# A change to a kernel

A Trainium2 kernel in raw Bass. Each change is traced through the code before it is run; then its result is given, and at the end why.

## The inputs

From the reference program:

~~~python
D_MODEL = 1024
BATCH = 1
SEQ = 512
DEPTH = 1
DEC_BATCH = 8
DEC_SEQ = 8
PAST_LEN = 1024
PAGE_SIZE = 128
HEAD_DIM = 64
N_HEADS = D_MODEL // (2 * HEAD_DIM)
N_KV_HEADS = N_HEADS // 2
KV_GROUP = N_HEADS // N_KV_HEADS
ATTN_WIDTH = N_HEADS * HEAD_DIM
KV_WIDTH = N_KV_HEADS * HEAD_DIM
N_IDX_HEADS = 8
IDX_DIM = 64
TOPK_MAX = 256
Q_BLOCK = 128
ROPE_THETA = 10000.0
POOL_WINDOWS = (2, 4, 8, 16)
N_POOL_GROUPS = len(POOL_WINDOWS)
POOL_WIDTH = D_MODEL // 2
POOL_GROUP = POOL_WIDTH // N_POOL_GROUPS
POOL_HIST = max(POOL_WINDOWS) - 1
N_GROUPS = 4
EXPERTS_PER_GROUP = 8
N_EXPERTS = N_GROUPS * EXPERTS_PER_GROUP
TOP_K = 2
D_EXPERT = D_MODEL // 2
MOE_BLOCK = 128
RMS_EPS = 1e-6
SEGMENTS = (ATTN_WIDTH, KV_WIDTH, KV_WIDTH, N_IDX_HEADS * IDX_DIM, IDX_DIM, N_IDX_HEADS,
            POOL_WIDTH, D_MODEL, D_MODEL)
PROJ_WIDTH = sum(SEGMENTS)
kernel_name = 'dsa_pool_gated_hmoe_step'
~~~

The reference program's inputs, by name, type and shape:

~~~text
x_prompt: float32 [1, 512, 1024]
x_sample: float32 [8, 8, 1024]
cache_k: float32 [1, 80, 128, 4, 64]
cache_v: float32 [1, 80, 128, 4, 64]
cache_idx_k: float32 [1, 80, 128, 64]
state_pool: float32 [1, 8, 15, 512]
page_table: int32 [8, 8]
attn_norm_g: float32 [1, 1024]
w_in: float32 [1, 1024, 4168]
w_pool: float32 [1, 4, 128, 128]
pool_scale: float32 [1, 512]
w_branch_attn: float32 [1, 512, 1024]
w_branch_pool: float32 [1, 512, 1024]
w_out: float32 [1, 1024, 1024]
ffn_norm_g: float32 [1, 1024]
w_router_group: float32 [1, 1024, 4]
b_router_group: float32 [1, 4]
w_router_expert: float32 [1, 1024, 32]
b_router_expert: float32 [1, 32]
w_exp_gate: float32 [1, 32, 1024, 512]
w_exp_up: float32 [1, 32, 1024, 512]
w_exp_down: float32 [1, 32, 512, 1024]
final_norm_g: float32 [1024]
~~~

## The kernel

This version passes the check below. Parts that the changes do not touch are left out, as marked.

~~~python
import numpy as np
from contextlib import ExitStack
import concourse.bass as bass
from concourse import mybir
F32 = mybir.dt.float32
BF16 = mybir.dt.bfloat16
I32 = mybir.dt.int32
ALU = mybir.AluOpType
ACT = mybir.ActivationFunctionType
AX = mybir.AxisListType.X
P = 128
D = 1024
KD = D // P
# ... lines 14 to 22 left out
TILES = 5
# ... lines 24 to 29 left out
UW = D // 2
EG, EPG = 4, 8
NE = EG * EPG
DE = D // 2
KE = DE // P
CAP = 64
MAXB = -(-NT // CAP)
NB = MAXB - 1
FIRST = NE * CAP
SLOTS = NE * CAP * MAXB
# ... lines 40 to 53 left out
def constants():
# ... lines 55 to 65 left out
    cur, prev, first, new, hist = [], [], [], [], []
    for w in WINDOWS:
# ... lines 68 to 70 left out
        first.append(inside / np.minimum(t_out + 1, w) - (t_in == t_out))
# ... lines 72 to 77 left out
    for name, m in (("bandcur", cur), ("bandprev", prev), ("bandfirst", first),
                    ("bandnew", new), ("bandhist", hist)):
        parts[name] = np.concatenate(m, axis=1)
    parts["newcausal"] = np.where(np.arange(DS)[None, :] <= t_in % DS, 0.0, -NEG)
# ... lines 82 to 87 left out
    parts["causal"] = np.where(t_out <= t_in, 0.0, -NEG)
# ... lines 89 to 93 left out
    parts["iota"] = np.tile(np.arange(max(NE, CAP)), (P, 1))
    parts["base"] = np.tile(np.arange(NE) * CAP, (P, 1))
    parts["jump"] = np.tile(FIRST - CAP + np.arange(NE) * (NB - 1) * CAP, (P, 1))
    parts["tok"] = np.arange(TILES)[None, :] * P + t_in
    parts["rowx"] = np.where(parts["tok"] < NT, 2 * parts["tok"] - ABSENT, 0)
    parts["lift"] = ABSENT + t_in // CAP
    parts["half"] = t_in // CAP
    parts["rowy"] = 2 * (np.arange(NE)[None, :] * CAP + t_in % CAP) + t_in // CAP
# ... lines 102 to 104 left out
    parts["last"] = odd * (CAP - 1) / P
    where, at = {}, 0
    for name, a in parts.items():
        where[name] = (at, a.shape[1])
        at += a.shape[1]
    return where, np.concatenate([np.asarray(a, np.float32) for a in parts.values()], axis=1)
def program(nc, consts, where, x_prompt, x_sample, cache_k, cache_v, cache_idx_k, state_pool, page_table,
            attn_norm_g, w_in, w_pool, pool_scale, w_branch_attn, w_branch_pool, w_out, ffn_norm_g,
            w_router_group, b_router_group, w_router_expert, b_router_expert,
            w_exp_gate, w_exp_up, w_exp_down, final_norm_g,
# ... lines 115 to 132 left out
    with ctx:
        AW = 53200
        arena = ctx.enter_context(nc.sbuf_tensor("arena", [P, AW], F32))
# ... lines 136 to 140 left out
        def at(off, *dims, rows=P):
            n = int(np.prod(dims))
            assert off + n <= AW, (off, dims)
            v = arena[0:rows, off:off + n]
            if len(dims) == 2:
                return v.rearrange("p (a b) -> p a b", b=dims[1])
            if len(dims) == 3:
                return v.rearrange("p (a b c) -> p a b c", b=dims[1], c=dims[2])
            return v
        def const(name, rows=P):
            o, n = where[name]
            return arena[0:rows, o:o + n]
        def bank(b, n=512, rows=slice(0, P), at0=0):
            return psum[rows, b * 512 + at0:b * 512 + at0 + n]
        cst_w = sum(n for _, n in where.values())
        XNT = 4160
        ATT = XNT + KD * NT
# ... lines 158 to 161 left out
        assert cst_w <= XNT - 80
        xnT = at(XNT, KD, NT)
        attnT = at(ATT, 4, NT)
        poT = at(POT, 4, NT)
        zrow = at(AW - 512, 512)
        wqi = at(ATT, KD, QIW)
        ring = [at(RING + s * SLOT, KD, 512) for s in range(2)]
        stats = at(XNT - 64, 64)
        grow = at(SMALL, P, rows=20)
# ... lines 171 to 175 left out
        ss3, rt3, rstd3 = stats[:, 50:55], stats[:, 55:60], stats[:, 20:25]
# ... lines 177 to 184 left out
        w2T = at(o, NS, rows=NI); o += NS
        expand_b = arena[0:NS, o:o + 256].bitcast(BF16); o += 256
        cols = at(o, 40); o += 40
        KIR = o
# ... lines 189 to 216 left out
        assert PR >= ZA and o <= ZB - 2 * NT
        o = PR
        sc_s = at(QZ + 4 * SEQ, LS, rows=NS)
        worked = at(QZ + 4 * SEQ + LS, LS, rows=NS)
        ties = at(PR + 4096, LS, rows=NS)
        assert QZ + 4 * SEQ + 2 * LS <= PR and PR + 4096 + LS <= ZB and 4 * SEQ + LS <= 4096
# ... lines 223 to 225 left out
        assert o <= ZB
        o = ZB
        xin = [at(ZB + i * D, D) for i in range(TILES)]
# ... lines 229 to 234 left out
        squares = at(o, D)
        diag = [at(o + D + s * P, P) for s in range(2)]
# ... lines 237 to 240 left out
        assert o <= AW - 512
# ... lines 242 to 244 left out
        vnew = at(KIR, DB, 256, rows=DS)
        BANDS, GAR = where["bandcur"][0], KIR + 2048
        assert where["causal"][0] >= BANDS + 4 * NT and GAR + 4 * NT <= MP
        sgA = [at(BANDS + k * NT, NT) for k in range(4)] + [at(GAR + k * NT, NT) for k in range(4)]
        gb_raw = [at(ZB - 2 * NT + k * NT, NT) for k in range(2)] + [at(MP, NT)] + [at(QZ + k * NT, NT) for k in range(4)]
        assert NT <= 5 * P
        pgi = arena[0:DB, XNT - 80:XNT - 80 + NPAGE].bitcast(I32)
        pgw = at(SMALL + P, P, rows=DB)
        gidx = at(XNT - 72, 8).bitcast(I32)
        dT = attnT
        rmax, nmax, esum, rsum = (cols[:, 4 * j:4 * j + 4] for j in range(4))
        smax, snmax, ssum, srec = (cols[:, 25 + j:26 + j] for j in range(4))
        o = SMALL
        SG = o
        sgB = [at(o + k * NT, NT) for k in range(KD)]
        assert SG + KD * NT <= GAR
        o = GAR + 4 * NT
        W0 = max(o, SG + 7000); o = W0 + 12288
        W2D = o
# ... lines 264 to 273 stand in the diff
        dest = arena[:, o:o + 2 * TILES].bitcast(I32).rearrange("p (k t) -> p k t", t=TILES); o += 2 * TILES
        toki = arena[:, o:o + TILES].bitcast(I32); o += TILES
        lastb = at(o, NE // 2).bitcast(BF16); o += NE // 2
# ... lines 277 to 283 stand in the diff
        signed = at(o, TILES, NE); o += TILES * NE
        assert o <= SG + 128 + 5 * D + 512
        W1 = SMALL - 12288
        assert W1 - D >= XNT + 4096 and SG + 128 + 5 * D <= GAR
        wg2 = at(XNT, KD, DE)
        o = SG + 128
        xs2 = [at(o, D), at(W1 - D, D)]
        xn2 = [at(o + D + s * D, D) for s in range(2)]
        xn2T = [at(o + 3 * D + s * D, KD, P) for s in range(2)]
        wu2 = [at(BANDS, 4, DE), at(GAR, 4, DE)]
# ... lines 294 to 306 stand in the diff
        syid = [arena[:, o + s:o + s + 1].bitcast(I32) for s in range(2)]; o += 2
        rowx, rowy = at(o, NE), at(o + NE, NE); o += 2 * NE
        oslot = arena[:, o:o + 1].bitcast(I32); o += 1
        orow = at(o, 1); o += 1
        assert o <= GAR
        wg = [at(b, KD, DE) for b in (W0, W1)]
        wu = [at(b + 4096, KD, DE) for b in (W0, W1)]
        wd = [at(b, KE, D) for b in (W0 + 8192, W1 + 8192, W2D)]
        wgu = [at(b, 2, KD * DE) for b in (W0, W1)]
        zeros = at(W1, 8 * D)
        YZ = (SLOTS - FIRST) // (8 * P)
        yg = [[at(W0 + (TILES * k + i) * D, D) for k in range(2)] for i in range(TILES)]
        yout = [at(W1 + i * D, D) for i in range(TILES)]
        xn2_d = nc.dram_tensor("xn2_d", (2 * NT, D // 2), F32, kind="Internal").ap()
        tab_d = nc.dram_tensor("tab_d", (SLOTS, 1), I32, kind="Internal").ap()
        y_d = nc.dram_tensor("y_d", (SLOTS, D), F32, kind="Internal").ap()
        y_halves = y_d.rearrange("r (h n) -> (r h) n", h=2)
        ident = const("ident")
        tab3 = {n: const(n).rearrange("p (t c) -> p t c", c=HALF) for n in ("cos", "nsin", "sin")}
        band = {n: const(n).rearrange("p (g c) -> p g c", g=NG)
                for n in ("bandcur", "bandprev", "bandfirst", "bandnew", "bandhist")}
        dmask = const("dmask").rearrange("p (b c) -> p b c", c=NS)
        expand_f = const("expand", NS)
        S = {n: sem(n) for n in ("""
            const_in tab_in const2_in page_in pg_wide gain_in gain_t wqi_in hist_in wpool_in vnew_in late_in st_ready
            gi_ready sq_done rt_done dg_ready xt_done xn_ready
            jp je ki_roped rope_done tp te qs_zero wr_zero
            wi_done wl_ready is_done rl_ready acc_done ss_done ss_relu sw_done acc_ev
            ki_out v_out u_out fill_out dt_done dt_ev po_done po_ev
            lg_done ml_done mx_done ex_done pn_done pv_done ot_ev mask_s ebf_ready
# ... lines 337 to 343 stand in the diff
        s_ring = [sem(f"ring_in{s}") for s in range(2)]
        s_rs = [sem(f"roped_stored{s}") for s in range(2)]
        s_idx = sem("idxpage_in")
        s_kin = [sem(f"kpage_in{b}") for b in range(2)]
        s_vin = [sem(f"vpage_in{b}") for b in range(2)]
        s_xst = [sem(f"xn2_stored{s}") for s in range(2)]
        M = [{n: sem(f"{n}{s}") for n in
              ("xg_in xt_done xt_ev gu_done silu h_ready "
               "ht_done ht_ev y_done y_ev y_st").split()} for s in range(2)]
        s_gu = [sem(f"gate_up_in{j}") for j in range(3)]
        s_wd = [sem(f"down_in{j}") for j in range(3)]
        GU_STEP = (32, 32, 48)
        OV, N0 = M[0], NE // 2
# ... lines 357 to 370 left out
        assert PRE <= 8 and EARLY <= 32 and EARLY - 16 <= 2 * len(gb_raw)
# ... lines 372 to 390 left out
        def _(sp):
            c0 = where["lane"][0] + 1
# ... lines 393 to 396 left out
            c1 = where["bandcur"][0]
# ... lines 398 to 415 left out
            sp.dma_start(np_sample[0, :, 0:HIST - DS, :], state_pool[0, :, DS:HIST, :]).then_inc(S["fill_out"], 16)
            load_ring(1)
            sp.wait_ge(S["zero_w"], 1)
            sp.dma_start(y_d[0:FIRST, :].rearrange("(p r) (h n) -> p (r h) n", p=P, h=2),
                         zrow.unsqueeze(1).to_broadcast([P, 2 * FIRST // P, 512])).then_inc(S["fill_out"], 16)
# ... lines 421 to 438 left out
            with nc.allow_non_contiguous_dma(reason="router weights and rows for all partitions"):
                sp.dma_start(g2cols, ffn_norm_g[0].rearrange("(p k) -> p k", k=KD)).then_inc(S["late_in"], 16)
                sp.dma_start(rbias[:, 0:EG], b_router_group.to_broadcast([P, EG])).then_inc(S["late_in"], 16)
                sp.dma_start(rbias[:, EG:], b_router_expert.to_broadcast([P, NE])).then_inc(S["late_in"], 16)
                sp.wait_ge(S["wr_zero"], 1)
                sp.dma_start(wr[:, :, 0:EG], w_router_group[0].rearrange("(k p) n -> p k n", p=P)).then_inc(S["late_in"], 16)
                sp.dma_start(wr[:, :, EG:EG + NE], w_router_expert[0].rearrange("(k p) n -> p k n", p=P)).then_inc(S["late_in"], 16)
            g_v = w_exp_gate[0].rearrange("e (p k) n -> e p (k n)", k=KD)
            u_v = w_exp_up[0].rearrange("e (p k) n -> e p (k n)", k=KD)
            d_v = w_exp_down[0].rearrange("e (q p t) n -> e p q (t n)", q=2, t=KE // 2)
            def flat(t):
# ... lines 450 to 463 stand in the diff
            def load_six(i, skip=0):
# ... lines 465 to 503 stand in the diff
                n = (NE - 5 + s) // 2 + 1
# ... lines 505 to 523 stand in the diff
            for i in range(TILES):
                sp.wait_ge(S["fin_ready"], i + 1)
                sp.dma_start(y_rows[i], yout[i][0:rows_of(i), :]).then_inc(S["y_out"], 16)
            sp.wait_ge(S["y_out"], 16 * TILES)
            sp.wait_ge(S["fill_out"], 32)
            stores_done(sp)
        @block.tensor
        def _(pe):
            jn, tn = [0], [0]
            def j_bank():
                if jn[0] >= 2:
# ... lines 535 to 598 left out
            def turn(job, n_blocks, rows, width):
                pe.wait_ge(S["rope_done"], job + 1)
                b = t_bank()
                for k in range(n_blocks):
                    last = pe.transpose(bank(b, rows, at0=k * width), roped[job % 2][0:rows, k * P:(k + 1) * P], ident[0:rows, 0:rows])
# ... lines 604 to 610 left out
            def index_prompt(j):
                i = QI_ORDER[j]
                L = P * (i + 1)
                for k in range(NI // 2):
# ... lines 615 to 619 left out
                    for a in range(2):
                        rows = slice(64 * a, 64 * a + 64)
                        last = pe.matmul(bank(4 + 2 * (u % 2) + a, L), qiT[j % 2][rows, k, :], kiT2[rows, 0:L], start=True, stop=True)
# ... lines 623 to 661 left out
            for bp in range(DB // 2):
# ... lines 663 to 665 left out
                for b2 in range(2):
                    for par in range(2):
                        rows = slice(64 * par, 64 * par + 64)
                        pe.matmul(bank(4 + par, 512, slice(64 * b2, 64 * b2 + 64)), qS[rows, 2 * bp + b2, :], kst[rows, b2, :], start=True, stop=True)
# ... lines 670 to 677 left out
                for c, (b, n) in enumerate(((2, 512), (3, 512), (7, DS))):
                    last = pe.matmul(bank(b, n, slice(0, NS)), wl[:, bp, :], rls[:, 512 * c:512 * c + n],
                                     start=(bp == 0), stop=(bp == DB // 2 - 1), skip_group_check=True)
# ... lines 681 to 683 left out
            for what, slot, first in (("q", R_Q, 4), ("k", R_KV, 9), ("u", R_U, 14)):
                ring_ready(slot)
                for i in range(TILES):
                    if what != "q" or i:
                        project(i, ring[slot % 2], 512)
                    if i == 0:
                        if what == "k":
                            turn(first - 1, 8, NS, NS)
                        elif what == "u":
                            turn(first - 1, 2, NS, P)
                    elif what != "u":
                        turn(first + i - 1, 4 if what == "q" else 2, rows_of(i - 1), P)
# ... lines 696 to 740 left out
            for u in range(U + 2):
                if u < U:
# ... lines 743 to 747 left out
                    for a in range(2):
                        rows = slice(64 * a, 64 * a + 64)
                        last = pe.matmul(bank(4 + a, P * (i + 1)), qT[rows, k, i * P:(i + 1) * P], kT[rows, k // 2, 0:P * (i + 1)],
# ... lines 751 to 777 left out
            for bp in range(DB // 2):
# ... lines 779 to 792 left out
                for c, n in enumerate((512, 512, DS)):
                    cs = slice(512 * c, 512 * c + n)
                    pe.matmul(bank(4 + c, n), expand_b[:, bp * P:(bp + 1) * P], msk[:, cs], start=True, stop=False, skip_group_check=True)
                    for b2 in range(2):
                        for pr in range(2):
                            at_row = 64 * b2 + 32 * pr
                            last = pe.matmul(bank(4 + c, n, slice(at_row, at_row + 32)), qs[:, 2 * bp + b2, pr, :], kTb[b2][:, pr, cs],
                                             start=False, stop=True, skip_group_check=True, tile_position=(0, at_row))
# ... lines 801 to 816 left out
                for r in range(RP):
                    for b2 in range(2):
                        rows = slice(64 * b2, 64 * b2 + 64)
                        pe.matmul(bank(7, 256, rows), probsT[:, r, rows], vb[:, b2, r * 256:(r + 1) * 256],
                                  start=(r == 0), stop=False)
                for b2 in range(2):
                    rows = slice(64 * b2, 64 * b2 + 64)
                    last = pe.matmul(bank(7, 256, rows), probsT[0:DS, RP, rows], vnew[:, 2 * bp + b2, :],
# ... lines 825 to 868 left out
            pe.wait_ge(S["late_in"], 80)
# ... lines 870 to 930 left out
            pe.wait_ge(S["oh_ready"], 1)
            for i in range(TILES):
                for k in range(2):
                    for half in range(2):
                        last = pe.matmul(bank(5, NE, slice(CAP * half, CAP * half + CAP)), onehot[:, i, k, :], t32[5 * k][:, i, :],
                                         start=(i == 0 and k == 0), stop=(i == TILES - 1 and k == 1))
            last.then_inc(S["tok_done"], 1)
            def turn_x(m, s, n):
                pe.wait_ge(m["xg_in"], 16 * (n + 1))
                pe.sem_inc(S["passed"], 1)
# ... lines 941 to 947 stand in the diff
                        pe.wait_ge(s_gu[j], halves)
# ... lines 949 to 960 stand in the diff
            def turn_h(m, s, n):
                pe.wait_ge(m["h_ready"], n + 1)
                pe.sem_inc(S["passed"], 1)
                for t in range(KE // 2):
                    last = pe.transpose(bank(1, P, at0=t * P), hb[s][:, t:KE // 2 * (P - 1) + t + 1:KE // 2], ident)
                last.then_inc(m["ht_done"], 1)
            def down(m, s, n, j=0):
                pe.wait_ge(m["ht_ev"], n + 1)
                for k in range(KE):
                    for half in range(2):
                        last = pe.matmul(bank(4 + s, 512, slice(64 * half, 64 * half + 64)), hT[s][:, k % 2, CAP * (k // 2):CAP * (k // 2) + CAP],
                                         wd[j][:, k, 512 * half:512 * half + 512],
                                         start=(k == 0), stop=(k == KE - 1))
                last.then_inc(m["y_done"], 1)
# ... lines 975 to 988 stand in the diff
                pe.wait_ge(s_wd[j], 16 * use)
                down(m, s, n, j)
            keep_busy(7, 5, resid[:, 0, 0:512])
            turn_x(M[0], 0, 0)
            pe.wait_ge(S["flag_ready"], 1)
            for c in range(6):
                expert(0, c, first=True)
            with pe.Fori(1, 5) as i:
                for c in range(6):
                    expert(i, c)
            for c in range(2):
                expert(5, c, last=True)
            pe.wait_ge(S["flag_ready"], 1)
            over = pe.value_load(flag[0:1, 0:1], min_val=0, max_val=NT)
            with pe.If(over > CAP):
                with pe.Fori(0, NE) as e:
                    pe.wait_ge(s_gu[0], 32 * (e + 12))
                    pe.wait_ge(s_wd[0], 16 * (e + 12))
                    pe.sem_inc(S["passed"], 1)
                    with pe.Fori(0, NB) as b:
                        n = e * NB + b + N0
                        turn_x(OV, 0, n)
                        gate_up(OV, 0, n)
# ... lines 1012 to 1016 left out
        def _(act):
# ... lines 1018 to 1031 left out
            for i in range(TILES):
# ... lines 1033 to 1036 left out
                act.activation(rt1[:, i:i + 1], ss1[:, i:i + 1], ACT.Sqrt, bias=eps, scale=1.0 / D).then_inc(S["rt_done"], 1)
# ... lines 1038 to 1206 left out
            for i in range(TILES):
# ... lines 1208 to 1211 left out
                act.activation(rt2[0:r, i:i + 1], ss2[0:r, i:i + 1], ACT.Sqrt, bias=eps[0:r], scale=1.0 / D).then_inc(S["rt2"], 1)
                act.wait_ge(S["rs2"], i + 1)
                if i >= 2:
                    act.wait_ge(s_xst[i % 2], 16 * (i // 2))
# ... lines 1216 to 1220 left out
            def silu(m, s, n):
                act.wait_ge(m["gu_done"], n + 1)
                act.activation(sg[s], bank(2 + s, DE // 2), ACT.Silu).then_inc(m["silu"], 1)
            def take_h(m, s, n):
                act.wait_ge(m["ht_done"], n + 1)
                act.copy(hT[s].rearrange("p k t -> p (k t)"), bank(1, KE * CAP)).then_inc(m["ht_ev"], 1)
            def expert_pair(i):
                for s in range(2):
                    silu(M[s], s, i)
                    take_h(M[s], s, i)
            expert_pair(0)
            with act.Fori(1, NE // 2 - 1) as i:
                expert_pair(i)
            expert_pair(NE // 2 - 1)
            act.wait_ge(M[1]["y_done"], NE // 2)
            act.wait_ge(M[1]["y_st"], 16 * (NE // 2 - 1))
            act.copy(yo[1], bank(5)).then_inc(M[1]["y_ev"], 1)
            act.wait_ge(S["flag_ready"], 1)
            over = act.value_load(flag[0:1, 0:1], min_val=0, max_val=NT)
            with act.If(over > CAP):
                with act.Fori(0, NE) as e:
                    with act.Fori(0, NB) as b:
# ... lines 1243 to 1248 left out
            for i in range(TILES):
                r = rows_of(i)
                act.wait_ge(S["y_comb"], TILES + i + 1)
                if i >= 2:
                    act.wait_ge(S["sq3"], i - 1)
                b = (4 + 2 * (i % 2)) * 512
                act.activation(psum[0:r, b:b + D], resid[0:r, i, :], ACT.Square, accum_out=ss3[0:r, i:i + 1]).then_inc(S["sq3"], 1)
                act.wait_ge(S["sq3"], i + 1)
                act.activation(rt3[0:r, i:i + 1], ss3[0:r, i:i + 1], ACT.Sqrt, bias=eps[0:r], scale=1.0 / D).then_inc(S["rt3"], 1)
        @block.vector
        def _(dve):
            chain = [0]
            def link(ins):
                chain[0] += 1
                ins.then_inc(S["dvc"], 1)
                dve.wait_ge(S["dvc"], chain[0])
# ... lines 1265 to 1270 left out
            dve.tensor_copy(pgw.rearrange("b (j g) -> b j g", g=GR), pgi.unsqueeze(2).to_broadcast([DB, NPAGE, GR])).then_inc(S["pg_wide"], 1)
# ... lines 1272 to 1281 left out
            for g in range(2 * TILES):
# ... lines 1283 to 1285 left out
                dve.tensor_tensor(xnT[:, 4 * half:4 * half + 4, i * P:i * P + r], bank(g % 2).rearrange("p (k t) -> p k t", t=P)[:, :, 0:r],
                                  gain1[:, 4 * half:4 * half + 4].unsqueeze(2).to_broadcast([P, 4, r]), ALU.mult).then_inc(S["xn_ready"], 1)
# ... lines 1288 to 1304 left out
            dve.tensor_tensor(wl, dmask, bank(6, NS).unsqueeze(1).to_broadcast([P, DB // 2, NS]), ALU.mult).then_inc(S["wl_ready"], 1)
            dve.wait_ge(S["zero_st"], 16)
            mx8, thr, ngt = cols[:, 16:24], cols[:, 23:24], cols[:, 24:25]
            def select(sc, L, k, rows, write_mask):
                w, gt, eq, rk = (a[0:rows, 0:L] for a in (work, gtm, eqm, rnk))
                m8, th, n = mx8[0:rows], thr[0:rows], ngt[0:rows]
# ... lines 1311 to 1330 left out
            link(dve.tensor_tensor(sc_s[:, PAST:LS], sc_s[:, PAST:LS], const("newcausal", NS), ALU.add))
# ... lines 1332 to 1430 left out
            def add_residual(i):
# ... lines 1432 to 1434 left out
                if i == PT_TILES:
                    dve.tensor_tensor(resid[0:r, i, 0:512], bank(4, 512, slice(0, r)), resid[0:r, i, 0:512], ALU.add)
                    dve.tensor_tensor(resid[0:r, i, 512:D], bank(4, 512, slice(r, 2 * r)), resid[0:r, i, 512:D], ALU.add).then_inc(S["h_add"], 1)
                else:
                    dve.tensor_tensor(resid[0:r, i, :], psum[0:r, b:b + D], resid[0:r, i, :], ALU.add).then_inc(S["h_add"], 1)
            def take_turned(i):
                r = rows_of(i)
                for half in range(2):
# ... lines 1443 to 1446 left out
                    dve.tensor_tensor(xn2T[i % 2][:, 4 * half:4 * half + 4, 0:r], bank(g % 2).rearrange("p (k t) -> p k t", t=P)[:, :, 0:r],
                                      gain2[:, 4 * half:4 * half + 4].unsqueeze(2).to_broadcast([P, 4, r]), ALU.mult).then_inc(S["x2e"], 1)
# ... lines 1449 to 1456 left out
            dve.tensor_tensor(signed, const("valid").unsqueeze(2).to_broadcast([P, TILES, NE]),
                              const("sign").unsqueeze(1).to_broadcast([P, TILES, NE]), ALU.mult)
            dve.tensor_copy(lastb, const("last"))
# ... lines 1460 to 1463 left out
            dve.wait_ge(S["late_in"], 80)
            iota = const("iota")
            def first_of(v, n, top, hot, a, b, low):
                shape = [P, v.shape[1], n]
                def over(x):
                    return x.unsqueeze(2).to_broadcast(shape)
                link(dve.tensor_reduce(top, v, AX, ALU.max))
                link(dve.tensor_tensor(a, v, over(top), ALU.is_equal))
                link(dve.scalar_tensor_tensor(b, a, -64.0, iota[:, 0:n].unsqueeze(1).to_broadcast(shape), ALU.mult, ALU.add))
                link(dve.tensor_reduce(low, b, AX, ALU.min))
                link(dve.tensor_tensor(hot, b, over(low), ALU.is_equal))
            def choose(t0, t1):
# ... lines 1476 to 1479 left out
                a, b, v, hot1, hot2, row2 = (t[:, ts, :] for t in t32)
                first_of(gl, EG, gm, gh, a[:, :, 0:EG], b[:, :, 0:EG], low)
                ins = dve.tensor_tensor(gsh[:, ts, :], gl, gm.unsqueeze(2).to_broadcast([P, n, EG]), ALU.subtract)
# ... lines 1483 to 1485 left out
                link(dve.tensor_tensor(v.rearrange("p t (g e) -> p t g e", e=EPG), el.rearrange("p t (g e) -> p t g e", e=EPG),
                                       gh.unsqueeze(3).to_broadcast([P, n, EG, EPG]), ALU.add))
# ... lines 1488 to 1496 left out
                rows = const("rowx")[:, ts].unsqueeze(2).to_broadcast(over_e)
                dve.tensor_tensor(a, hot1, rows, ALU.mult)
                dve.tensor_tensor(row2, hot2, rows, ALU.mult)
# ... lines 1500 to 1510 left out
                add_residual(i)
            take_logits(TILES - 2)
            take_turned(TILES - 1)
            take_logits(TILES - 1)
            dve.wait_ge(S["r_add"], TILES)
            choose(FIRST_TILES, TILES)
            over_e = [P, TILES, NE]
            dve.wait_ge(S["rank_done"], 1)
            rank = bank(4, TILES * NE).rearrange("p (t e) -> p t e", e=NE)
            dve.tensor_tensor(t32[1], rank, t32[3], ALU.mult)
# ... lines 1521 to 1526 stand in the diff
            ins.then_inc(S["oh_ready"], 1)
            dve.wait_ge(S["oh_ready"], 1)
            for hot, r, sl in ((t32[3], r1, s1), (t32[4], r2, s2)):
                dve.tensor_tensor(t32[1], hot, const("base").unsqueeze(1).to_broadcast(over_e), ALU.mult)
                link(dve.tensor_tensor(t32[2], hot, const("jump").unsqueeze(1).to_broadcast(over_e), ALU.mult))
                dve.tensor_reduce(sl, t32[1], AX, ALU.add)
                link(dve.tensor_reduce(gmax, t32[2], AX, ALU.add))
                dve.tensor_tensor(sl, sl, r, ALU.add)
                if hot is t32[3]:
                    dve.wait_ge(S["tok_done"], 1)
                    dve.tensor_scalar(sidx2, bank(5, 2), const("lift"), None, ALU.add).then_inc(S["tok_out"], 1)
                    dve.tensor_scalar(rowx, bank(5, NE), const("lift"), None, ALU.add)
                    link(dve.tensor_scalar(rowy, bank(5, NE), 0.0, float(ABSENT), ALU.is_ge, ALU.mult))
                    dve.tensor_tensor(rowy, rowy, const("rowy"), ALU.add).then_inc(S["tok_out"], 1)
                link(dve.tensor_scalar(pmax, r, -1.0, CAP - 1.0, ALU.mult, ALU.add))
# ... lines 1542 to 1544 left out
                link(dve.scalar_tensor_tensor(gmax, pmax, CAP - 0.5, gmax, ALU.is_gt, ALU.mult))
# ... lines 1546 to 1548 left out
            link(dve.tensor_tensor(t32[1][:, 0, :], bank(4, NE, at0=TILES * NE), const("sign"), ALU.mult))
            link(dve.tensor_reduce(least[:, 0:1], t32[1][:, 0, :], AX, ALU.max))
            dve.tensor_copy(flag, least[:, 0:1]).then_inc(S["flag_ready"], 1)
            def take_x(m, s, n):
                dve.wait_ge(m["xt_done"], n + 1)
                dve.tensor_tensor(xT[s].rearrange("p t (h c) -> p t h c", h=2), bank(0).rearrange("p (t h c) -> p t h c", h=2, c=CAP),
                                  g2cols.rearrange("p (h t) -> p t h", t=KD // 2).unsqueeze(3).to_broadcast([P, KD // 2, 2, CAP]),
                                  ALU.mult).then_inc(m["xt_ev"], 1)
            take_x(M[0], 0, 0)
# ... lines 1558 to 1565 left out
            for w, first, second in ((w_lo, top1, top2), (w_hi, top2, top1)):
                link(dve.tensor_tensor(gw, w1, first, ALU.mult))
# ... lines 1568 to 1570 left out
            link(dve.scalar_tensor_tensor(w_early, gw, FIRST - CAP - 0.5, w_lo, ALU.is_lt, ALU.mult))
            link(dve.tensor_tensor(w_late, w_lo, w_early, ALU.subtract))
            def expert_h(m, s, n):
                dve.wait_ge(m["silu"], n + 1)
                dve.tensor_tensor(hb[s], sg[s], bank(2 + s, DE // 2, at0=DE // 2), ALU.mult).then_inc(m["h_ready"], 1)
            def expert(m, s, n, stored=None, ahead=True):
                expert_h(m, s, n)
                if ahead:
                    take_x(M[1 - s], 1 - s, n + s)
                dve.wait_ge(m["y_done"], n + 1)
# ... lines 1581 to 1583 left out
            def add_rows(i, k, w):
                r = rows_of(i)
                return dve.scalar_tensor_tensor(resid[0:r, i, :], yg[i][k][0:r, :], w[0:r, i:i + 1], resid[0:r, i, :], ALU.mult, ALU.add)
            for s in range(2):
                expert(M[s], s, 0)
            with dve.Fori(1, NE // 2 - 1) as i:
                for s in range(2):
                    expert(M[s], s, i, 16 * i)
            expert(M[0], 0, NE // 2 - 1, 16 * (NE // 2 - 1))
            expert_h(M[1], 1, NE // 2 - 1)
            for i in range(TILES):
                dve.wait_ge(s_y[i], 16)
                add_rows(i, 0, w_early).then_inc(S["y_comb"], 1)
            dve.wait_ge(S["y_comb"], TILES)
            dve.wait_ge(S["flag_ready"], 1)
            over = dve.value_load(flag[0:1, 0:1], min_val=0, max_val=NT)
            with dve.If(over > CAP):
                with dve.Fori(N0, N0 + NE * NB) as n:
# ... lines 1602 to 1609 left out
            def final(i):
                r = rows_of(i)
                if i == 0:
                    dve.wait_ge(S["late_in"], 96)
                dve.wait_ge(S["rt3"], i + 1)
                dve.reciprocal(rstd3[0:r, i:i + 1], rt3[0:r, i:i + 1]).then_inc(S["rs3"], 1)
                dve.wait_ge(S["rs3"], i + 1)
                dve.scalar_tensor_tensor(yout[i][0:r, :], resid[0:r, i, :], rstd3[0:r, i:i + 1], fgrow[0:r, :], ALU.mult, ALU.mult).then_inc(S["fin_ready"], 1)
            for i in range(TILES):
                dve.wait_ge(s_y[i], 32)
                add_rows(i, 1, w_hi).then_inc(S["y_comb"], 1)
# ... lines 1621 to 1624 left out
        def _(pool):
            chain = [0]
            def link(ins):
                chain[0] += 1
                ins.then_inc(S["plc"], 1)
                pool.wait_ge(S["plc"], chain[0])
            def gather(out, src, index, done):
                pool.indirect_dma_start(out, None, src, bass.IndirectOffsetOnAxis(ap=index, axis=0)).then_inc(done, 16)
            def gather_x(s, done):
                pool.indirect_dma_start(xg[s], None, xn2_d, bass.IndirectOffsetOnAxis(ap=sidx[s], axis=0),
                                        bounds_check=2 * NT - 1, oob_is_err=False).then_inc(done, 16)
            def scatter_y(s, done):
                pool.indirect_dma_start(y_halves, bass.IndirectOffsetOnAxis(ap=syid[s], axis=0), yo[s], None,
# ... lines 1638 to 1643 left out
            def rotate(src, i, heads):
# ... lines 1645 to 1649 left out
                def t(name):
                    return tab3[name][0:r, i, :].unsqueeze(1).to_broadcast(full)
# ... lines 1652 to 1735 left out
            pool.wait_ge(S["late_in"], 80)
            for i in range(TILES):
                r = rows_of(i)
                pool.wait_ge(S["xn2_r"], i + 1)
                pool.dma_start(xn2_d[2 * i * P:2 * (i * P + r), :].rearrange("(n h) d -> n (h d)", h=2), xn2[i % 2][0:r, :]).then_inc(s_xst[i % 2], 16)
            pool.wait_ge(s_xst[0], 48)
            pool.wait_ge(s_xst[1], 32)
            pool.wait_ge(S["fill_out"], 32)
            pool.memset(xg[0], 0.0)
            link(pool.memset(xg[1], 0.0))
            pool.wait_ge(S["tok_out"], 1)
            for e in range(2):
                gather_x(e, M[e]["xg_in"])
            pool.wait_ge(S["tok_out"], 2)
            with pool.Fori(1, NE // 2) as i:
                for s in range(2):
                    pool.wait_ge(M[s]["xt_done"], i)
                    pool.tensor_copy(sidx[s], rowx[:, bass.ds(2 * i + s, 1)]).then_inc(S["sidx_set"], 1)
                    pool.wait_ge(S["sidx_set"], 4 * i + 2 * s - 3)
                    pool.sem_inc(S["passed"], 1)
                    gather_x(s, M[s]["xg_in"])
                    pool.wait_ge(M[s]["y_ev"], i)
                    pool.sem_inc(S["passed"], 1)
                    pool.tensor_copy(syid[s], rowy[:, bass.ds(2 * i + s - 2, 1)]).then_inc(S["sidx_set"], 1)
                    pool.wait_ge(S["sidx_set"], 4 * i + 2 * s - 2)
                    pool.sem_inc(S["passed"], 1)
                    scatter_y(s, M[s]["y_st"])
            def rows_last(s):
                pool.wait_ge(M[s]["y_st"], 16 * (NE // 2 - 1))
                pool.tensor_copy(syid[s], rowy[:, NE - 2 + s:NE - 1 + s]).then_inc(S["sidx_set"], 1)
                pool.wait_ge(S["sidx_set"], 2 * NE - 3 + s)
            def store_last(s):
                pool.wait_ge(M[s]["y_ev"], NE // 2)
                scatter_y(s, M[s]["y_st"])
# ... lines 1770 to 1773 left out
            pool.wait_ge(M[0]["y_st"], 16 * (NE // 2))
            pool.wait_ge(M[1]["y_st"], 16 * (NE // 2 - 1))
            for i in range(TILES):
                r = rows_of(i)
                pool.indirect_dma_start(yg[i][0][0:r, :], None, y_d[0:FIRST - CAP, :], bass.IndirectOffsetOnAxis(ap=dest[0:r, 0, i:i + 1], axis=0),
                                        bounds_check=FIRST - CAP - 1, oob_is_err=False).then_inc(s_y[i], 16)
            store_last(1)
            pool.wait_ge(S["flag_ready"], 1)
            over = pool.value_load(flag[0:1, 0:1], min_val=0, max_val=NT)
            def combine(k, rows, done):
                for i in range(TILES):
# ... lines 1785 to 1787 left out
                    gather(yg[i][k][0:r, :], rows, dest[0:r, k, i:i + 1], done[i])
            with pool.If(over > CAP):
                for s in range(2):
                    pool.wait_ge(M[s]["y_st"], 16 * (NE // 2))
                    pool.wait_ge(M[s]["y_done"], NE // 2)
                pool.wait_ge(S["zero_st"], 16)
                pool.wait_ge(S["tri_ready"], 2)
                for i in range(TILES):
                    r = rows_of(i)
                    for k in range(2):
                        pool.indirect_dma_start(tab_d, bass.IndirectOffsetOnAxis(ap=dest[0:r, k, i:i + 1], axis=0),
# ... lines 1799 to 1806 left out
                with pool.Fori(0, NE) as e:
                    with pool.Fori(0, NB) as b:
                        n = e * NB + b
                        pool.wait_ge(OV["xt_done"], n + N0)
                        for half in range(2):
                            pool.dma_start(oslot[CAP * half:CAP * half + CAP, :], tab_d[bass.ds(n * CAP + FIRST, CAP), :]).then_inc(S["sidx_in"], 16)
                        pool.wait_ge(S["sidx_in"], 32 * n + 32)
                        pool.sem_inc(S["passed"], 1)
                        pool.tensor_scalar(orow, oslot, float(ABSENT), 2.0, ALU.min, ALU.mult).then_inc(S["sidx_set"], 1)
                        pool.wait_ge(S["sidx_set"], 2 * NE - 1 + 2 * n)
                        pool.sem_inc(S["passed"], 1)
                        pool.tensor_scalar(sidx[0], orow, const("half"), None, ALU.add).then_inc(S["sidx_set"], 1)
                        pool.wait_ge(S["sidx_set"], 2 * NE + 2 * n)
                        pool.sem_inc(S["passed"], 1)
                        gather_x(0, OV["xg_in"])
                        pool.wait_ge(OV["y_ev"], n + N0 + 1)
                        pool.sem_inc(S["passed"], 1)
                        rows = y_d[bass.ds(n * CAP + FIRST, CAP), :]
                        for half in range(2):
                            pool.dma_start(rows[:, 512 * half:512 * half + 512], yo[0][64 * half:64 * half + 64, :]).then_inc(OV["y_st"], 16)
                pool.wait_ge(OV["y_st"], 32 * (N0 + NE * NB) - 16 * N0)
                pool.wait_ge(S["y_comb"], TILES)
                combine(0, y_d, [S["sc_st"]] * TILES)
                combine(1, y_d, s_y)
            with pool.Else():
                pool.wait_ge(M[1]["y_st"], 16 * (NE // 2))
# ... lines 1833 to 1838 left out
def kernel(**inputs):
# ... lines 1840 to 1842 left out
    where, consts = constants()
# ... lines 1844 to 1851 left out
~~~

## The check

Each version is built for the chip and then run in the instruction-level simulator with its race detector on. The run must end, and the outputs must be finite and agree with the reference within bounds. A version can fail by a data race, a semaphore race, a deadlock, NaN or inf, wrong values, a read of memory that it has not written, or a refusal by the build. The simulator fills memory that was never written with NaN and refuses most reads of bytes that still belong to an earlier tile. The race detector takes semaphore waits and drains, with what follows from them, as order. Queue order serves between TensorE's matmuls and transposes, except in the row-tile case below; on another engine it does not order a compute instruction's write after an earlier compute instruction's read, whatever the distance. It also counts as data races, when nothing orders them, two engines on one PSUM bank and 32-partition quadrant, reads included; two matmuls from different row tiles of one tiling mode into one bank and quadrant; and two Pool instructions in which different Q7 cores both read or both write the same 16 partitions, the cores being counted from each operand's start partition. A wait on an engine's compute instruction covers its earlier compute instructions. Most reads of SBUF or PSUM bytes last written under another tensor's name are refused, padding included.

## Change 1, to the kernel above

~~~diff
--- before.py
+++ after.py
@@ -264,10 +264,9 @@
         wr = at(W2D + 2 * D, KD, P); o += 4 * D
         assert W2D + 2 * D >= ZB and KD * P == D
         resid = at(o, TILES, D); o += TILES * D
-        fgrow = at(where["newcausal"][0], D)
+        fgrow = at(XNT, D)
         assert where["newcausal"][0] >= BANDS + 4 * DE and where["newcausal"][0] + D <= where["tri"][0]
         RT = o
-        t32 = [at(o + j * 160, TILES, NE) for j in range(6)]; o += 960
         gmax, least, top1, top2, vdf, vex, gw, s1, s2, w1, w2, w_lo, w_hi, r1, r2, w_early, w_late = (at(o + j * TILES, TILES) for j in range(17)); o += 17 * TILES
         ghot, gsh, gex = (at(o + j * TILES * EG, TILES, EG) for j in range(3)); o += 3 * TILES * EG
         ab = at(o, 80).bitcast(BF16).rearrange("p (t e) -> p t e", e=NE); o += 80
@@ -277,7 +276,9 @@
         pmax = at(o, TILES); o += TILES
         g2cols = at(o, KD); o += KD
         flag = arena[:, o:o + 1].bitcast(I32); o += 1
-        assert o <= AW - 512, o
+        LATE_ROOM = AW - 1024
+        assert o <= LATE_ROOM, o
+        t32 = [at(LATE_ROOM + j * 160, TILES, NE) for j in range(6)]
         o = SG + 128 + 5 * D
         rbias = at(o, EG + NE); o += EG + NE
         lg = at(o, TILES, EG + NE); o += TILES * (EG + NE)
@@ -294,13 +295,15 @@
         o = SG
         trib = at(o, 64).bitcast(BF16); o += 64
         oneb = at(o, 64).bitcast(BF16); o += 64
-        xg = [at(o + s * D, 512) for s in range(2)]; o += 2 * D
-        xT = [at(o + s * 512, KD // 2, P) for s in range(2)]; o += 1024
-        sg = [at(o + s * 512, DE // 2) for s in range(2)]; o += 1024
-        hb = [at(o + s * 512, DE // 2) for s in range(2)]; o += 1024
+        xg = [at(o + s * 512, 512) for s in range(2)]; o += D
+        xT = [at(o + s * 512, KD // 2, P) for s in range(2)]; o += D
+        onehot = at(o, TILES, 2, CAP)
+        sg = [at(o + s * 256, DE // 2) for s in range(2)]; o += 512
+        hb = [at(o + s * 256, DE // 2) for s in range(2)]; o += 512
+        assert o == SG + 128 + 3 * D
+        wg3 = [at(o, 4, DE), at(where["newcausal"][0], 2, DE), at(LATE_ROOM, 2, DE)]; o += 2 * D
         hT = [at(o + s * 256, KE // 2, P) for s in range(2)]; o += 512
         yo = [at(W1 - D + s * 512, 512) for s in range(2)]
-        onehot = at(SG + 128 + 4 * D, TILES, 2, CAP)
         assert TILES * 2 * CAP <= D and 2 * CAP == P
         sidx2 = arena[:, o:o + 2].bitcast(I32); o += 2
         sidx = [sidx2[:, s:s + 1] for s in range(2)]
@@ -337,7 +340,7 @@
             sl_done smx_done sex_done srec_done spv_done son_done sot_done sot_ev knew_ev att_all
             g_done raw_ev gs_done gate_ev br_ev m_done h_done h_add sq2 rt2 rs2 x2t x2e xn2_r r_done r_add
             gexp_in gexp_out tri_ready a_ready rank_done flag_ready zero_st zero_w dest_ready sc_st
-            y_comb sq3 rt3 rs3 fin_ready y_out part_in sidx_set oh_ready tok_done tok_out sidx_in dvc plc passed first_half""").split()}
+            y_comb sq3 rt3 rs3 fin_ready y_out part_in sidx_set oh_ready tok_done tok_out sidx_in dvc plc passed first_half halves_in""").split()}
         s_x = [sem(f"x_in{i}") for i in range(TILES)]
         s_y = [sem(f"y_rows_in{i}") for i in range(TILES)]
         s_res = sem("resid_in")
@@ -450,14 +453,15 @@
                 return t.rearrange("p k n -> p (k n)")
             def by_half(t):
                 return t.rearrange("p (q t) n -> p q (t n)", q=2)
-            def load_gate_up(e, j):
-                gate, up = g_v[bass.ds(e, 1), :, :].squeeze(0), u_v[bass.ds(e, 1), :, :].squeeze(0)
+            def load_gate(e, jg, j):
+                w = wg2 if jg == 2 else wg[jg]
+                sp.dma_start(flat(w), g_v[bass.ds(e, 1), :, :].squeeze(0)).then_inc(s_gu[j], 16)
+            def load_up(e, j):
+                up = u_v[bass.ds(e, 1), :, :].squeeze(0)
                 if j == 2:
-                    sp.dma_start(flat(wg2), gate).then_inc(s_gu[j], 16)
                     for h in range(2):
                         sp.dma_start(flat(wu2[h]), up[:, 4 * DE * h:4 * DE * (h + 1)]).then_inc(s_gu[j], 16)
                 else:
-                    sp.dma_start(flat(wg[j]), gate).then_inc(s_gu[j], 16)
                     sp.dma_start(flat(wu[j]), up).then_inc(s_gu[j], 16)
             def load_down(e, j):
                 sp.dma_start(by_half(wd[j]), d_v[bass.ds(e, 1), :, :].squeeze(0)).then_inc(s_wd[j], 16)
@@ -465,39 +469,55 @@
                 for c in range(skip, 6):
                     used = M[(c - 3) % 2]
                     sp.wait_ge(used["gu_done"], 3 * i + (c - 3) // 2 + 1)
-                    load_gate_up(6 * i + c, c % 3)
+                    load_gate(6 * i + c, (c - 1) % 3, c % 3)
+                    load_up(6 * i + c, c % 3)
                     sp.wait_ge(used["y_done"], 3 * i + (c - 3) // 2 + 1)
                     load_down(6 * i + c, c % 3)
-            load_gate_up(0, 0)
+            load_gate(0, 0, 0)
+            load_up(0, 0)
             load_down(0, 0)
-            sp.dma_start(flat(wg2), g_v[2]).then_inc(s_gu[2], 16)
+            load_gate(2, 2, 2)
             load_ring(9)
             load_ring(10)
-            sp.dma_start(flat(wg[1]), g_v[1]).then_inc(s_gu[1], 16)
+            load_gate(1, 1, 1)
             sp.wait_ge(S["h_done"], TILES)
-            sp.dma_start(flat(wu[1]), u_v[1]).then_inc(s_gu[1], 16)
+            load_up(1, 1)
             load_down(1, 1)
             sp.wait_ge(s_xst[0], 48)
             sp.wait_ge(s_xst[1], 32)
-            sp.dma_start(flat(wu2[0]), u_v[2, :, 0:4 * DE]).then_inc(s_gu[2], 16)
-            sp.dma_start(flat(wu2[1]), u_v[2, :, 4 * DE:]).then_inc(s_gu[2], 16)
+            load_up(2, 2)
+            sp.wait_ge(M[1]["xg_in"], 16)
+            load_down(2, 2)
             sp.wait_ge(S["r_done"], TILES)
-            load_down(2, 2)
-            sp.wait_ge(M[1]["xg_in"], 16)
+            sp.dma_start(flat(wg3[0]), g_v[3, :, 0:4 * DE]).then_inc(S["part_in"], 16)
+            sp.dma_start(flat(wg3[1]), g_v[3, :, 4 * DE:6 * DE]).then_inc(S["part_in"], 16)
             sp.wait_ge(S["late_in"], 80)
-            sp.dma_start(fgrow, final_norm_g.unsqueeze(0).to_broadcast([P, D])).then_inc(S["late_in"], 16)
+            sp.wait_ge(S["fill_out"], 32)
+            sp.wait_ge(S["flag_ready"], 1)
+            sp.wait_ge(s_gu[0], GU_STEP[0])
+            sp.dma_start(flat(wg3[2]), g_v[3, :, 6 * DE:]).then_inc(s_gu[0], 16)
+            sp.wait_ge(s_gu[1], GU_STEP[1])
             for half in range(2):
                 if half:
                     sp.wait_ge(M[0]["gu_done"], 1)
                 else:
                     sp.wait_ge(S["first_half"], 1)
-                ks = slice(4 * half, 4 * half + 4)
-                for w, v in ((wg[0], g_v), (wu[0], u_v)):
-                    sp.dma_start(flat(w[:, ks, :]), v[3, :, 4 * half * DE:4 * (half + 1) * DE]).then_inc(s_gu[0] if half else S["part_in"], 16)
+                ks, cs = slice(4 * half, 4 * half + 4), slice(4 * half * DE, 4 * (half + 1) * DE)
+                sp.dma_start(flat(wu[0][:, ks, :]), u_v[3, :, cs]).then_inc(s_gu[0] if half else S["halves_in"], 16)
+                sp.dma_start(flat(wg[0][:, ks, :]), g_v[4, :, cs]).then_inc(s_gu[1] if half else S["halves_in"], 16)
             sp.wait_ge(M[0]["y_done"], 1)
             load_down(3, 0)
-            load_six(0, skip=4)
-            with sp.Fori(1, 5) as i:
+            for e in range(4, 7):
+                sp.wait_ge(M[(e - 3) % 2]["gu_done"], (e - 3) // 2 + 1)
+                load_up(e, e % 3)
+                if e < 6:
+                    j = (e + 1) % 3
+                    sp.wait_ge(s_gu[j], GU_STEP[j] * ((e + 1) // 3))
+                    load_gate(e + 1, e % 3, j)
+                sp.wait_ge(M[(e - 3) % 2]["y_done"], (e - 3) // 2 + 1)
+                load_down(e, e % 3)
+            load_six(1, skip=1)
+            with sp.Fori(2, 5) as i:
                 load_six(i)
             for s in range(2):
                 m = M[1 - s]
@@ -505,19 +525,23 @@
                 sp.wait_ge(m["gu_done"], n)
                 if s:
                     sp.wait_ge(S["part_in"], 64)
+                gate = wg[0] if s else wg2
                 for half in range(2):
-                    ks = slice(4 * half, 4 * half + 4)
-                    for w, v in ((wg[s], g_v), (wu[s], u_v)):
-                        sp.dma_start(flat(w[:, ks, :]), v[NE - 2 + s, :, 4 * half * DE:4 * (half + 1) * DE]).then_inc(s_gu[s] if half else S["part_in"], 16)
+                    ks, cs = slice(4 * half, 4 * half + 4), slice(4 * half * DE, 4 * (half + 1) * DE)
+                    for w, v in ((gate, g_v), (wu[s], u_v)):
+                        sp.dma_start(flat(w[:, ks, :]), v[NE - 2 + s, :, cs]).then_inc(s_gu[s] if half else S["part_in"], 16)
                 sp.wait_ge(m["y_done"], n)
                 load_down(NE - 2 + s, s)
+            sp.wait_ge(M[1]["gu_done"], NE // 2 - 1)
+            sp.dma_start(fgrow, final_norm_g.unsqueeze(0).to_broadcast([P, D])).then_inc(S["late_in"], 16)
             sp.wait_ge(S["flag_ready"], 1)
             over = sp.value_load(flag[0:1, 0:1], min_val=0, max_val=NT)
             with sp.If(over > CAP):
                 sp.wait_ge(S["y_comb"], TILES)
                 with sp.Fori(0, NE) as e:
                     sp.wait_ge(OV["y_done"], e * NB + N0)
-                    load_gate_up(e, 0)
+                    load_gate(e, 0, 0)
+                    load_up(e, 0)
                     load_down(e, 0)
             with sp.Else():
                 sp.nop()
@@ -941,7 +965,7 @@
                 for t in range(KD // 2):
                     last = pe.transpose(bank(0, P, at0=t * P), xg[s][:, t:KD // 2 * (P - 1) + t + 1:KD // 2], ident)
                 last.then_inc(m["xt_done"], 1)
-            def gate_up(m, s, n, j=0, halves=None, first=False):
+            def gate_up(m, s, n, jg=0, j=0, halves=None, first=False):
                 pe.wait_ge(m["xt_ev"], n + 1)
                 for k in range(KD):
                     if halves and k == 4:
@@ -949,12 +973,17 @@
                     x_k = xT[s][:, k % 4, CAP * (k // 4):CAP * (k // 4) + CAP]
                     for q in range(2):
                         rows, cut = slice(CAP * q, CAP * q + CAP), slice(256 * q, 256 * q + 256)
-                        if j == 2:
-                            pe.matmul(bank(2 + s, 256, rows), x_k, wg2[:, k, cut], start=(k == 0), stop=(k == KD - 1), skip_group_check=True)
-                            last = pe.matmul(bank(2 + s, 256, rows, 256), x_k, wu2[k // 4][:, k % 4, cut], start=False, stop=(k == KD - 1), skip_group_check=True)
-                        else:
+                        if jg == j and j < 2:
                             last = pe.matmul(bank(2 + s, 512, rows).rearrange("p (w n) -> p w n", w=2), x_k,
                                              wgu[j][:, :, DE * k + 256 * q:DE * k + 256 * q + 256], start=(k == 0), stop=(k == KD - 1))
+                        else:
+                            if jg == 3:
+                                gate = wg3[0][:, k, cut] if k < 4 else wg3[k // 2 - 1][:, k % 2, cut]
+                            else:
+                                gate = (wg2 if jg == 2 else wg[jg])[:, k, cut]
+                            up = wu2[k // 4][:, k % 4, cut] if j == 2 else wu[j][:, k, cut]
+                            pe.matmul(bank(2 + s, 256, rows), x_k, gate, start=(k == 0), stop=(k == KD - 1), skip_group_check=True)
+                            last = pe.matmul(bank(2 + s, 256, rows, 256), x_k, up, start=False, stop=(k == KD - 1), skip_group_check=True)
                     if first and k == 3:
                         last.then_inc(S["first_half"], 1)
                 last.then_inc(m["gu_done"], 1)
@@ -975,14 +1004,16 @@
             def expert(i, c, last=False, first=False):
                 s, j = c % 2, c % 3
                 m, n, use = M[s], 3 * i + c // 2, 2 * i + c // 3 + 1
+                jg = c if first and c < 4 else (c - 1) % 3
                 if last:
                     pe.wait_ge(S["part_in"], 64 + 32 * s)
-                    gate_up(m, s, n, j, GU_STEP[j] * use)
+                    gate_up(m, s, n, jg, j, GU_STEP[j] * use)
                 else:
                     if first and c == 3:
                         pe.wait_ge(S["part_in"], 32)
+                        pe.wait_ge(S["halves_in"], 32)
                     pe.wait_ge(s_gu[j], GU_STEP[j] * use)
-                    gate_up(m, s, n, j, first=first and c == 0)
+                    gate_up(m, s, n, jg, j, first=first and c == 0)
                 if not (last and s):
                     turn_x(M[1 - s], 1 - s, n + s)
                 turn_h(m, s, n)
@@ -1521,6 +1552,7 @@
             link(dve.tensor_tensor(t32[2], rank, t32[4], ALU.mult))
             dve.tensor_reduce(r1, t32[1], AX, ALU.add)
             link(dve.tensor_reduce(r2, t32[2], AX, ALU.add))
+            dve.wait_ge(s_xst[1], 32)
             for k, r in enumerate((r1, r2)):
                 ins = dve.tensor_tensor(onehot[:, :, k, :], iota[:, 0:CAP].unsqueeze(1).to_broadcast([P, TILES, CAP]),
                                         r.unsqueeze(2).to_broadcast([P, TILES, CAP]), ALU.is_equal)
~~~

### Trace

**Step 1. The hunks in order.**
- `fgrow` moves from the newcausal columns to `at(XNT, D)`. The six `t32` tables move to `LATE_ROOM = AW - 1024`.
- `xg`, `sg` and `hb` are packed tighter, and `onehot` now shares the words of `sg`/`hb`. `wg3` is new, in three pieces: SG+128+3D, newcausal and LATE_ROOM.
- Semaphore `halves_in` is added.
- `load_gate_up` splits into `load_gate(e, jg, j)` and `load_up(e, j)`, so from expert 4 on a gate lives in buffer (c-1)%3, and an up in c%3.
- The SP prologue is rewritten. `load_six` starts at i=1 with skip=1, and the Fori starts at 2.
- The SP tail loads expert 30's gate into `wg2` and expert 31's into `wg[0]`, then loads `fgrow`.
- PE `gate_up`/`expert` take `jg`. DVE gains `dve.wait_ge(s_xst[1], 32)`.

**Step 2. Space.** The removed `o += 960` lowers `o` by 960 words, while the limit falls by 512, from AW-512 to AW-1024. The old assert therefore implies the new one. `t32` takes 6·160 = 960 words, and 960 ≤ 1024. `wg3[2]` is 2·512 = 1024 words and ends exactly at AW. For the packing: 128 + D (xg) + D (xT) + 512 + 512 gives SG+128+3D, matching the assert; 2D more for `wg3[0]` (4·512) ends at SG+128+5D, where `hT` started before.

**Step 3. `onehot` over `xn2[1]`.** `onehot` is 640 words from SG+128+2D, which is exactly where `xn2[1]` starts. Could the last Pool store of `xn2[1]` still be reading? Tiles 1 and 3 store from it, 2·16 = 32, and the added wait for 32 comes before the write. ACT's later write of `sg` follows `gu_done`, and on PE that follows the `onehot` matmuls.

**Step 4. `wg3` destinations.** `wg3[0]` covers `xn2T`, and its load follows `r_done` ≥ TILES. `wg3[2]` covers `t32` and `zrow`. The zero store from `zrow` is covered by `fill_out` ≥ 32; `t32` is covered by `flag_ready`, with the PE reads covered through DVE's `tok_done` wait. DVE lines 1558-1565 are left out, so a later `t32` use there cannot be excluded or claimed.

**Step 5. `load_down(2, 2)` now precedes the `r_done` wait.** `wd[2]` at W2D covers `wr` at W2D+2D, which the router matmuls read. The new predecessor is `M[1]["xg_in"]` ≥ 16. That gather follows `tok_out`, which follows `tok_done`, a PE matmul issued after the router work. PE matmuls complete in program order, so the reads are over.

**Step 6. Semaphore counts at the start.**
- Expert 0: s_gu[0] = 32. Expert 1: s_gu[1] = 32. Expert 2: s_gu[2] = 16 + 32 = 48.
- Expert 3 (jg=3, j=0): part_in 32, halves_in 32, then s_gu[0] gains 16 (`wg3[2]`) + 16 (second up half) = 64 = 32·2.
- Expert 4 (jg=0, j=1): s_gu[1] gains 16 (second gate half) + 16 (`load_up(4,1)`) = 64. The first gate half was counted in halves_in, which PE awaited at expert 3.
- Expert 5 (jg=1, j=2): gate 16 after `s_gu[2]` ≥ 48, then up 32, making 96.
- Expert 6 (jg=2, j=0): gate 16 after `s_gu[0]` ≥ 64, up 16, making 96 = 32·3.

The early-increment waits (`s_gu[0]`, `s_gu[1]` ≥ GU_STEP) stop two uses from mixing on one count, and no cycle appears: PE's expert 0 needs none of the loads that SP holds for `flag_ready`.

**Step 7. Buffer reuse, middle trips.** Expert 7 loads `wg[0]`/`wu[1]` after M[0] gu_done ≥ 3, which is expert 4, the last user of both. Expert 12 loads `wg2`/`wu[0]` after M[1] gu_done ≥ 6-2+1 = 5, expert 9, whose jg is 2 and j is 0. The rotation agrees with PE's `jg = c if first and c < 4 else (c - 1) % 3`.

**Step 8. Last trips.** For s=0, n = 27//2+1 = 14 on M[1], so expert 27 is done; it used `wg2` and `wu[0]`. Expert 30's gate therefore goes into `wg2` safely. For s=1, n = 15 on M[0] means expert 28 is done; it used `wg[0]`, `wu[1]`. part_in goes 32, 64, 96, as `64 + 32 * s` asks. s_gu[0] ends at 352 = 32·11, and the overflow count 32·(0+12) = 384 follows.

**Step 9. `fgrow` against `wg2`.** `fgrow = at(XNT, D)` and `wg2 = at(XNT, KD, DE)`, so `fgrow` is rows k=0 and k=1 of `wg2`. The load stands behind `sp.wait_ge(M[1]["gu_done"], NE // 2 - 1)`, which is M[1] ≥ 15. Which expert is that? M[1] holds odd experts, and its 15th increment is n=14, expert 29. Who reads `wg2` last? PE's `expert(5, 0, last=True)` has s=0, n=15, jg = (0-1)%3 = 2: expert 30 reads `wg2[:, k, cut]` for k = 0 to 7, and signals M[0] gu_done 16. Expert 29's own gate is jg = 4%3 = 1, so it is not a `wg2` user at all.

Does an earlier SP wait cover expert 30? The tail's waits are M[1] 14, M[0] gu_done 15 and y_done 15 (expert 28), and part_in ≥ 64, which counts loads only. Nothing on SP waits for M[0] gu_done 16. PE does not wait for `late_in` 96 before expert 30 either; only DVE's `final` does. The DMA write and the PE reads are unordered.

It is also close in time: expert 30's gate_up comes on PE soon after gu_done of expert 29, with only expert 29's remaining transposes and down product between, just when SP releases the row. The write can land before k=0 and k=1 are read, replacing gate weights with `final_norm_g`.

**Step 10. Remaining places.** In the overflow branch SP waits for `y_comb` ≥ TILES. DVE reaches that after `expert_h` of expert 31, hence after its reads of `wg[0]`, so `load_gate(0, 0, 0)` is ordered. The split matmul path opens the bank with start=True on the gate and start=False on disjoint columns for up; the first clears the bank's bits in those quadrants, so up overwrites as intended, which fits the PSUM rules of the Trainium skill.

**Step 11. Weighing.** Counts, space and early placements hold where printed. The one fault is the `fgrow` load, released one expert too early over expert 30's gate. The missing order exists on every schedule, so the race detector should report DMA write against PE read; wrong values would be only a consequence. The forecast is a data race at XNT.

Verdict before the run: it fails with a data race (chance of passing: 4 in 100).

### Result

The version failed with a data race.

~~~text
RaceCondition: Single-core race (core 0)
READ(arena) without proper synchronization with prior op WRITE(arena) that updates late_in to 96, but this READ only waited on late_in >= 80. The prior op is SDMA packets on HWDGE queue of SP (qSPDynamicHW) engines 0,1,2,3,4,5,6,7,8,9,10,11,12,13,14,15 (#164 on engine 0).
Prior Instruction I-307 :  SP DMACopy wait:S[gu_done1]>=15 out=[dt.float32@arena_set+4160:[[53200, 128], [1, 1024]]] in=[dt.float32@in_final_norm_g_set:[[0, 128], [1, 1024]]] queue=qSPDynamicHW mode=Copy oob_is_err=True cce_op=AluOpType.bypass single_packet=False ant_dge_precooked=True  update:S[late_in]+=16
Current Instruction I-3010 :  PE Matmult wait:S[xt_ev0]>=16 out=[dt.float32@psum_set+1024:[[4096, 64], [1, 256]]] in=[dt.float32@arena_set+4160:[[53200, 128], [1, 256]], dt.float32@arena_set+22784:[[53200, 128], [1, 64]]] start_tensor_calc=True stop_tensor_calc=False tile_size=(128, 64) tile_position=(0, 0) 
~~~

## Trying a fix

Step 9 found it: I-307 writes `fgrow` at 4160 after gu_done1 ≥ 15, while I-3010 reads expert 30's gate there. SP needs `M[0]["gu_done"]` 16. Same slip: Pool's `yg[i][0]` gathers overwrite `wg[0]`, now expert 31's gate, and need `M[1]["gu_done"]` 16.

~~~diff
--- before.py
+++ after.py
@@ -533,5 +533,5 @@
                 sp.wait_ge(m["y_done"], n)
                 load_down(NE - 2 + s, s)
-            sp.wait_ge(M[1]["gu_done"], NE // 2 - 1)
+            sp.wait_ge(M[0]["gu_done"], NE // 2)
             sp.dma_start(fgrow, final_norm_g.unsqueeze(0).to_broadcast([P, D])).then_inc(S["late_in"], 16)
             sp.wait_ge(S["flag_ready"], 1)
@@ -1806,4 +1806,5 @@
             pool.wait_ge(M[0]["y_st"], 16 * (NE // 2))
             pool.wait_ge(M[1]["y_st"], 16 * (NE // 2 - 1))
+            pool.wait_ge(M[1]["gu_done"], NE // 2)
             for i in range(TILES):
                 r = rows_of(i)
~~~

Count 16 on M[0] ends expert 30's reads of `wg2`; count 16 on M[1] ends expert 31's reads of `wg[0]`. Expert 31's weights are issued by SP before the moved wait, and its rows are gathered in Pool's loop, so neither wait should close a cycle. No semaphore total or address changes. The remaining risk is a fault in the tail or overflow path, part of which is left out, that the first race hid. Chance of passing: 88 in 100.

The patched version passed the check.

The run confirms that the patched version has no race left that the check sees; it was not run on a chip. Both waits cure by real order, though the Pool wait was not tested alone. Given up is the overlap of the `fgrow` load with expert 30's gate reads, and of the first gathers with expert 31's. `fgrow` could also return to the newcausal columns, where `wg3[1]` is last read by expert 3.

## Why change 1 failed

The deciding rule, that engines synchronise only through semaphores, is from the Trainium skill's architecture page. Before the change `fgrow` lay at the newcausal columns, outside every expert weight buffer, and expert 31 read its gate from `wg[1]`, outside the `yg` rows.

A chip could compute wrong values: the same page calls unsynchronised concurrent access to one memory a real hazard, and `final_norm_g` could replace gate weights.

The trace in hindsight. The forecast was right. Step 9 decided it. Its "only" is false in one detail that leaves the race as it is: before expert 30's `gate_up`, PE also transposes expert 30's rows, in the `turn_x` call of expert 29.

Step 11 is likely false in "The one fault is the `fgrow` load". Pool gathers `yg[i][0]` into 5·1024 = 5120 words from W0, over all 4096 words of `wg[0]`. Its printed waits before the first try were `M[0]["y_st"]` 256 (expert 30) and `M[1]["y_st"]` 240 (expert 29), and expert 31 reads `wg[0]`. This is likely a second race, which no run showed by itself; four Pool lines just before are left out. The patched version closes it with its wait for `M[1]["gu_done"]`.

Step 4's doubt about left-out `t32` lines is settled for the simulator: the patched version keeps `t32` and `wg3` there and passes.

To carry over. When weight buffers change their rotation, recompute for the last experts which one reads each buffer last, and check that every load or gather placed over it is ordered after that expert's reads.
